# A change to a kernel

A Trainium2 kernel in raw Bass. Each change is traced through the code before it is run; then its result is given, and at the end why.

## The inputs

From the reference program:

~~~python
D_MODEL = 2048
BATCH = 1
SEQ = 256
DEPTH = 1
DEC_BATCH = 8
DEC_SEQ = 16
PAST_LEN = 128
CHUNK = 64
HEAD_DIM = 128
FOX_HEADS = 8
FOX_WIDTH = FOX_HEADS * HEAD_DIM
GDN_HEADS = 8
GDN_DK = 128
GDN_DV = 128
GDN_QK_WIDTH = GDN_HEADS * GDN_DK
GDN_V_WIDTH = GDN_HEADS * GDN_DV
GDN_CONV_CH = 2 * GDN_QK_WIDTH + GDN_V_WIDTH
CONV_W = 4
MIX_WIDTH = FOX_WIDTH + GDN_V_WIDTH
IN_SPLITS = (FOX_WIDTH, FOX_WIDTH, FOX_WIDTH, FOX_HEADS,
             GDN_QK_WIDTH, GDN_QK_WIDTH, GDN_V_WIDTH, GDN_HEADS, GDN_HEADS, GDN_V_WIDTH)
IN_COLS = sum(IN_SPLITS)
QBLK = 128
D_FF = ((8 * D_MODEL + 3 * 256 - 1) // (3 * 256)) * 256
DEEPNORM_ALPHA = (2 * DEPTH) ** 0.25
DEEPNORM_BETA = (8 * DEPTH) ** -0.25
FGATE_BIAS_MEAN = 2.0
DT_MIN = 0.001
DT_MAX = 0.1
LN_EPS = 1e-5
RMS_EPS = 1e-6
L2_EPS = 1e-6
kernel_name = 'hybrid_fox_gdn_streaming_encoder_step'
~~~

The reference program's inputs, by name, type and shape:

~~~text
x_prompt: float32 [1, 256, 2048]
x_sample: float32 [8, 16, 2048]
cache_fox_k: float32 [1, 8, 128, 8, 128]
cache_fox_v: float32 [1, 8, 128, 8, 128]
cache_fox_logf: float32 [1, 8, 128, 8]
state_gdn: float32 [1, 8, 8, 128, 128]
state_gdn_conv: float32 [1, 8, 3, 3072]
ln_in_g: float32 [2048]
ln_in_b: float32 [2048]
w_in: float32 [1, 2048, 7192]
fox_f_bias: float32 [1, 8]
fox_norm_w: float32 [1, 128]
gdn_conv_w: float32 [1, 4, 3072]
gdn_a_log: float32 [1, 8]
gdn_dt_bias: float32 [1, 8]
gdn_norm_w: float32 [1, 128]
w_out: float32 [1, 2048, 2048]
ln_mix_g: float32 [1, 2048]
ln_mix_b: float32 [1, 2048]
ffn_w_gate: float32 [1, 2048, 5632]
ffn_w_up: float32 [1, 2048, 5632]
ffn_w_down: float32 [1, 5632, 2048]
ln_ffn_g: float32 [1, 2048]
ln_ffn_b: float32 [1, 2048]
~~~

## The kernel

This version passes the check below. Parts that the changes do not touch are left out, as marked.

~~~python
from contextlib import ExitStack
import numpy as np
import concourse.bass as bass
from concourse import mybir
F32 = mybir.dt.float32
F32R = mybir.dt.float32r
I32 = mybir.dt.int32
ALU = mybir.AluOpType
ACT = mybir.ActivationFunctionType
AX = mybir.AxisListType.X
P = 128
D = 2048
TT = 3
TOK = TT * P
HEADS = 8
HD = 128
NB = 8
NQ = 16
DFF = 5632
KD = D // P
CW = 512
RAW = 8
RING = 4
A_ACT, A_DVE = 3, 3
LAG = 3
SLOTS = 3
# ... lines 27 to 37 left out
G_OUT = G_GDN + HEADS * NP_IN
NCB = D // CW
OUT_LATE = 4
OUT_ORDER = [(0, k) for k in range(NP_IN - 1)] + [(1, k) for k in range(OUT_LATE)] + [(0, NP_IN - 1)] \
    + [(1, k) for k in range(OUT_LATE, NP_IN)] + [(c, k) for c in range(2, NCB) for k in range(NP_IN)]
OUT_KEPT, OUT_KEPT_FROM, OUT_KEPT_EVERY, OUT_KEPT_AT = 8, 20, 4, 3
OUT_RING = range(NP_IN - OUT_KEPT - RING, NP_IN - OUT_KEPT)
NP_OUT = NCB * NP_IN
OUT_STREAM = []
for n, (c, k) in enumerate(OUT_ORDER[:NP_OUT - OUT_KEPT]):
    OUT_STREAM.append((c, k, None))
    kept = (n - OUT_KEPT_FROM) // OUT_KEPT_EVERY
# ... lines 50 to 72 left out
C_ID, C_ONE, C_LP, C_LS, C_UP, C_US = (P * n for n in range(6))
# ... lines 74 to 90 left out
LEVEL_AT = (0, 18, 21, 24, 28, 31, 34)
LEVELS_DONE = 37
# ... lines 93 to 113 left out
class Course:
    def __init__(self, program):
        self.program, self.at = program, next(program)
    def upto(self, slot):
        while self.at is not None and (slot is None or self.at <= slot):
            self.at = next(self.program, None)
def encoder_layer(nc, x_prompt, x_sample, cache_k, cache_v, cache_logf, state_gdn, state_conv, ln_in_g, ln_in_b,
# ... lines 121 to 126 left out
    def sem(name):
        if name not in sems:
            sems[name] = top.enter_context(nc.semaphore(name))
        return sems[name]
# ... lines 131 to 136 left out
        return sem(next(name for name, steps in GATE_STEPS.items() if step in steps))
# ... lines 138 to 142 left out
    def sb(ctx, name, shape, dt=F32):
        return ctx.enter_context(nc.sbuf_tensor(name, shape, dt))
    with top:
# ... lines 146 to 153 left out
        bank = [top.enter_context(nc.psum_tensor(f"bank{n}", [P, 512], F32)) for n in range(8)]
        ident, ones = cn[:, C_ID:C_ID + P], cn[:, C_ONE:C_ONE + P]
# ... lines 156 to 173 left out
        def plain_parts(w, row, c0, slot, dmas=1):
            part = CW // dmas
# ... lines 176 to 193 left out
        def split_act(act, g0, n, i=0, per=0, width=CW):
# ... lines 195 to 198 left out
            nc.scalar.activation(w_hi[:, g % RING, 0:width], raw[:, g % RAW, 0:width], ACT.Copy).then_inc(sem("w_high"), 1)
# ... lines 200 to 204 left out
        def keep_act(act, g, kept):
            act.wait_ge(sem(f"w_loaded{g % RAW}"), landed(g, 0, 0, 0))
            nc.scalar.activation(kept_hi[:, kept, :], raw[:, g % RAW, :], ACT.Copy).then_inc(sem("w_high"), 1)
# ... lines 208 to 233 left out
        def gemm_tiles_last(pe, g0, pieces, hi, lo, k0, acc, name, block):
            def product(n, t):
                g = g0 + n
                pe.wait_ge(sem("w_split"), g + 1)
                if n == 0:
                    pe.wait_ge(sem(name + "_free"), TT * (block - 1) + t + 1)
                for j, (l, r) in enumerate(((hi, w_hi), (hi, w_lo), (lo, w_hi))):
                    last = nc.tensor.matmul(acc[t][:, :], l[:, k0 + n, t * P:(t + 1) * P], r[:, g % RING, :],
                                            start=(n == 0 and j == 0), stop=(n == pieces - 1 and j == 2))
                if t == TT - 1:
                    last.then_inc(sem("w_used"), 1)
                elif n == pieces - 1:
                    last.then_inc(sem(name + "_done"), 1)
# ... lines 247 to 269 left out
        def link(dve, ins):
            chain[0] += 1
            ins.then_inc(sem("dve_chain"), 1)
# ... lines 273 to 363 left out
        def act_block(act, g0, i, per, mixer, evac, width=CW):
# ... lines 365 to 373 left out
        def dve_block(dve, g0, i, per, mixer, width=CW):
# ... lines 375 to 381 left out
        with mid:
# ... lines 383 to 386 left out
            mixG_hi = sb(mid, "mixG_hi", [P, HEADS, TOK], F32R)
            mixG_lo = sb(mid, "mixG_lo", [P, HEADS, TOK], F32R)
# ... lines 389 to 404 left out
            gbuf = sb(mid, "gbuf", [P, TT, CW])
            with ExitStack() as ctx:
# ... lines 407 to 428 left out
                def start_pool(pool):
                    pool.dma_start(ident, const_in[:, C_ID:C_ID + P]).then_inc(sem("consts"), 16)
# ... lines 431 to 515 left out
            b3, b4, b5, b6, b7 = bank[3:8]
            def tiles(ap, n=TT):
                return ap.rearrange("p (t c) -> p t c", t=n)
# ... lines 519 to 526 left out
            with ExitStack() as ctx:
# ... lines 528 to 558 left out
                def gates_pe(pe):
# ... lines 560 to 564 left out
                    def sums(col, pairs):
                        for j, (l, r) in enumerate(pairs):
                            ins = nc.tensor.matmul(sums_ps[:, col:col + r.free_size()], l, r,
# ... lines 568 to 636 left out
                def fox_pe(pe, h, first=False):
                    later = FIRST_LATER if first else 0
                    def W(name):
                        pe.wait_ge(sem(name), h + 1)
# ... lines 641 to 689 left out
                    nc.tensor.transpose(b7[:, 0:P], sc[:, 2, 0:P], ident).then_inc(sem("f_pT_ps1"), 1)
# ... lines 691 to 710 left out
                def fox_act(act, h, first=False):
                    later = FIRST_LATER if first else 0
                    def W(name):
                        act.wait_ge(sem(name), h + 1)
# ... lines 715 to 725 left out
                    nc.scalar.activation(kcT[:, 0:512], b5[:, :], ACT.Copy).then_inc(sem("f_kcT0"), 1)
                    yield 8
                    W("f_kcT_ps1")
                    nc.scalar.activation(kcT[:, 512:], b6[:, :], ACT.Copy).then_inc(sem("f_kcT1"), 1)
# ... lines 730 to 740 left out
                    nc.scalar.activation(pT[:, 0:4, :], tiles(b6[:, :], 4), ACT.Copy).then_inc(sem("f_pT0"), 1)
# ... lines 742 to 745 left out
                def fox_dve(dve, h, first=False):
                    later = FIRST_LATER if first else 0
                    def W(name):
                        dve.wait_ge(sem(name), h + 1)
                    own = [0]
                    def after(ins):
                        own[0] += 1
                        ins.then_inc(sem("f_own"), 1)
                        dve.wait_ge(sem("f_own"), F_OWN * h + own[0])
                    def key_columns():
                        nc.vector.tensor_scalar(ncol[:].unsqueeze(2), cfox[:, :, bass.ds(h, 1)], -1.0, None, ALU.mult)
                        nc.vector.tensor_scalar(nrep[:].rearrange("p (b i) -> p b i", b=NB),
                                                ccache[:, :, bass.ds(h, 1)].broadcast_to([P, NB, NQ]), -1.0, None,
# ... lines 759 to 769 left out
                    nc.vector.tensor_copy(kT, b4[:, 0:TOK]).then_inc(sem("f_kT"), 1)
# ... lines 771 to 777 left out
                    nc.vector.tensor_tensor(fb[:, 0, :], b7[:, 0:P], cn[:, C_MP + P:C_MP + 2 * P], ALU.add)
                    nc.vector.tensor_tensor(fb[:, 1:5, :], tiles(b7[:, :], 4), tiles(cn[:, C_MP:C_MP + 4 * P], 4),
                                            ALU.add).then_inc(sem("f_fb"), 1)
                    yield 10 + later
                    W("f_sp_ps"), W("f_fb")
                    nc.vector.scalar_tensor_tensor(
                        out=sc[:, 1, :], in0=b3[:, 0:2 * P], scalar=cfox[:, 1, bass.ds(h, 1)],
                        in1=fb[:, 1:3, :].rearrange("p a c -> p (a c)"), op0=ALU.add, op1=ALU.add)
                    nc.vector.scalar_tensor_tensor(
                        out=sc[:, 0, 0:P], in0=b3[:, 2 * P:3 * P], scalar=cfox[:, 0, bass.ds(h, 1)],
                        in1=fb[:, 0, :], op0=ALU.add, op1=ALU.add)
                    yield 14 + later
                    W("f_ss_ps")
                    after(nc.vector.scalar_tensor_tensor(
                        out=sc[:, 2, :], in0=b4[:, 0:2 * P], scalar=cfox[:, 2, bass.ds(h, 1)],
                        in1=fb[:, 3:5, :].rearrange("p a c -> p (a c)"), op0=ALU.add, op1=ALU.add))
# ... lines 794 to 798 left out
                    part = bass.ds(h * (D // HEADS), D // HEADS)
                    for n, op in ((0, ALU.mult), (1, ALU.add)):
                        after(nc.vector.tensor_tensor(
                            x_res[:, :, part], x_res[:, :, part],
                            gb0w[:, n, part].unsqueeze(1).broadcast_to([P, TT, D // HEADS]), op))
# ... lines 804 to 807 left out
                    nc.vector.tensor_copy(by_parity(pm[:]), of_parity(b7[:, 0:P])).then_inc(sem("f_pT1"), 1)
                    yield 29 + later
                    W("f_o_ps"), W("f_rden")
                    for t in range(TT):
                        last = nc.vector.tensor_scalar(fo[:, t, :], b5[:, t * P:(t + 1) * P], rden[:, t:t + 1], None,
# ... lines 813 to 819 left out
                    after(nc.vector.tensor_scalar(fss[:], fss[:], 1.0 / HD, 1e-6, ALU.mult, ALU.add))
# ... lines 821 to 827 left out
                    nc.vector.scalar_tensor_tensor(
                        out=mixF_lo[:, bass.ds(h, 1), :], in0=b3[:, 0:TOK].unsqueeze(1), scalar=nwf[:],
                        in1=mixF_hi[:, bass.ds(h, 1), :], op0=ALU.mult, op1=ALU.subtract).then_inc(sem("f_mix"), 1)
                    assert own[0] == F_OWN
                def first_evac(act, t):
                    wait_acc(act, "acc", 0, t, G_FOX + NP_IN)
                    nc.scalar.activation(fbuf[:, t, :], bank[t][:, 0:3 * HD], ACT.Copy)
                    nc.scalar.activation(gate[:, t, :], bank[t][:, 3 * HD:GATES], ACT.Copy).then_inc(sem("acc_free"), 1)
                def fox_evac(act, h, t):
                    wait_acc(act, "acc", h, t, G_FOX + NP_IN * (h + 1))
                    nc.scalar.activation(fbuf[:, t, :], bank[t][:, 0:3 * HD], ACT.Copy)\
                        .then_inc(sem("acc_free"), 1)
                def gdn_evac(act, h, t):
                    wait_acc(act, "acc", HEADS + h, t, G_GDN + NP_IN * (h + 1))
                    nc.scalar.activation(gbuf[:, t, :], bank[t][:, :], ACT.Copy).then_inc(sem("acc_free"), 1)
# ... lines 843 to 852 left out
                def fox_pool(pool):
                    def load_cache(dst, src, h, name):
                        pool.dma_start(dst[:], src[0, :, :, bass.ds(h, 1), :].rearrange("b t o d -> t b (o d)"))\
                            .then_inc(sem(name), 16)
                    def store(h, last):
                        pool_wait(pool, sem("acc_free"), TT * (h + 1))
                        for part, prompt, sample in ((1, o_kp, o_ks), (2, o_vp, o_vs)):
                            c = slice(part * HD, (part + 1) * HD)
                            pool.dma_start(prompt[0, 0, :, bass.ds(h, 1), :].rearrange("(t p) o d -> p t (o d)", p=P),
                                           fbuf[:, 0:2, c]).then_inc(sem("f_stored"), 16)
                            pool.dma_start(sample[0, :, :, bass.ds(h, 1), :].rearrange("b s o d -> (b s) (o d)"),
# ... lines 864 to 905 left out
            with ExitStack() as ctx:
                early = sb(ctx, "early", [P, 3 * SEG * (NQ + 3)])
                ext = early[:].rearrange("p (a s q) -> p a s q", a=3, s=SEG)
                A, B = (early[:, n * TOK:(n + 1) * TOK].rearrange("p (t c) -> p t c", t=TT) for n in range(2))
                T = sb(ctx, "g_T", [P, TT, P])
                cv = work_a[:, 0:3 * TOK].rearrange("p (a c) -> p a c", a=3)
                gqT, gkT = cv[:, 0, :], cv[:, 1, :]
                oq = cv[:, 2, :].rearrange("p (t c) -> p t c", t=TT)
                R, vn, nv = (work_a[:, (3 + n) * TOK:(4 + n) * TOK].rearrange("p (t c) -> p t c", t=TT)
                             for n in range(3))
                ke = sb(ctx, "ke", [P, TT, HD])
                dec = sb(ctx, "dec", [P, TT, P])
                go = dec
# ... lines 919 to 922 left out
                S = work_b[:, 0:NB * HD].rearrange("p (b c) -> p b c", b=NB)
# ... lines 924 to 931 left out
                gkr = sb(ctx, "gkr", [P, 2, TT])
                nrs = sb(ctx, "nrs", [P, TT])
                npol = sb(ctx, "npol", [P, TT])
                grs = sb(ctx, "grs", [P, TT])
                zg = gbuf[:, :, 0:HD]
                cvb = (b4, b5, b3)
                lv = [cn[:, C_LV + n * P:C_LV + (n + 1) * P] for n in range(LEVELS)]
                def n_tiles(level):
# ... lines 940 to 945 stand in the diff
                    def L(name, n, per_head):
                        pe.wait_ge(sem(name), per_head * h + n)
                    yield 2
                    pe.wait_ge(sem("acc_free"), TT * (HEADS + h + 1))
                    for p, a in enumerate(GDN_KIND):
# ... lines 951 to 956 stand in the diff
                    yield 5
                    W("g_gcol")
                    for t in range(TT):
                        last = nc.tensor.transpose(tl(b7, t), gcol[:, t:t + 1].broadcast_to([P, P]), ident)
                    last.then_inc(sem("g_dec_ps"), 1)
                    yield 9
                    L("g_cv", 1, 3), W("g_mix")
                    for t in range(TT):
                        last = nc.tensor.transpose(tl(b6, t), tl(gkT, t), ident)
                    last.then_inc(sem("g_tok_ps"), 1)
                    for t in range(TT):
                        last = nc.tensor.matmul(tl(b4, t), tl(gkT, t), tl(gkT, t), start=True, stop=True)
# ... lines 969 to 971 left out
                    nc.tensor.transpose(tl(b7, 0), T[:, 0, :], ident).then_inc(sem("g_U1a_ps"), 1)
                    W("g_ke")
                    for t in (1, 2):
                        last = nc.tensor.transpose(tl(b6, t), T[:, t, :], ident)
# ... lines 976 to 978 left out
                    for t in range(TT):
                        last = nc.tensor.transpose(tl(b5, t), tl(gqT, t), ident)
                    last.then_inc(sem("g_tok_ps"), 1)
                    for n in range(1, LEVELS):
                        yield LEVEL_AT[n]
                        L("g_Ua", n, LEVELS)
                        if n == 5:
                            for t in range(TT):
                                last = nc.tensor.matmul(tl(b4, t + 1), tl(gqT, t), tl(gkT, t), start=True, stop=True)
# ... lines 988 to 990 left out
                        nc.tensor.matmul(tl(b4, 0), A[:, 0, :], U[:, 0, :], start=True, stop=True)\
                            .then_inc(sem("g_Za_ps"), 1)
                        if n > 1:
                            nc.tensor.transpose(tl(b5, 1), U[:, 0, :], ident).then_inc(sem("g_Ta_ps"), 1)
                        L("g_Ub", n, LEVELS)
                        for t in range(1, n_tiles(n)):
                            last = nc.tensor.matmul(tl(b6, t), A[:, t, :], U[:, t, :], start=True, stop=True)
                        last.then_inc(sem("g_Zb_ps"), 1)
                        if n > 1:
                            for t in range(1, n_tiles(n)):
                                last = nc.tensor.transpose(b7[:, (t - 1) * P:t * P], U[:, t, :], ident)
                            last.then_inc(sem("g_Tb_ps"), 1)
                        yield LEVEL_AT[n] + 1
# ... lines 1004 to 1008 left out
                        nc.tensor.matmul(tl(b5, 0), T[:, 0, :], Z[:, 0, :], start=True, stop=True)\
# ... lines 1010 to 1013 left out
                        for t in range(1, n_tiles(n)):
                            last = nc.tensor.matmul(tl(b7, t + 1), T[:, t, :], Z[:, t, :], start=True, stop=True)
                        last.then_inc(sem("g_UZb_ps"), 1)
                        if n == 3:
                            L("g_cv", 3, 3)
                            for t in range(TT):
                                last = nc.tensor.transpose(tl(b3, t), tl(cv[:, 2, :], t), ident)
                            last.then_inc(sem("g_tok_ps"), 1)
                        if n == 5:
# ... lines 1023 to 1025 left out
                            for m in range(2):
                                for a, j, c in pairs():
                                    last = nc.tensor.matmul(
                                        b3[c, m * P:(m + 1) * P], kqm[:, m, a * P + 32 * j:a * P + 32 * j + 32],
                                        S[:, 2 * j + a, :], start=(a == 0), stop=(a == 1))
                            last.then_inc(sem("g_ks_ps"), 1)
                        if n == 6:
                            W("g_oq2")
                            for t in range(TT):
                                last = nc.tensor.transpose(tl(b3, t), qkd[:, t, :], ident)
                            last.then_inc(sem("g_qkdT_ps"), 1)
                    yield LEVELS_DONE - 1
                    W("g_qkdT")
                    nc.tensor.matmul(tl(b3, 0), U[:, 2, :], R[:, 2, :], start=True, stop=True)\
                        .then_inc(sem("g_v2_ps"), 1)
                    yield LEVELS_DONE
                    L("g_Ua", LEVELS, LEVELS)
                    nc.tensor.matmul(tl(b6, 0), U[:, 0, :], nv[:, 0, :], start=True, stop=True)\
                        .then_inc(sem("g_v0_ps"), 1)
                    yield LEVELS_DONE + 1
                    W("g_v0")
                    nc.tensor.matmul(tl(b4, 0), ke[:, 0, :], vn[:, 0, :], start=True, stop=True)\
                        .then_inc(sem("g_S1_ps"), 1)
                    W("g_v2")
                    nc.tensor.matmul(tl(b3, 2), qkdT[:, 2, :], vn[:, 2, :], start=True, stop=True)
                    nc.tensor.matmul(tl(b3, 0), qkdT[:, 0, :], vn[:, 0, :], start=True, stop=True)
                    yield LEVELS_DONE + 2
                    W("g_S1")
# ... lines 1054 to 1081 stand in the diff
                        act.wait_ge(sem(name), h + 1)
                    def L(name, n, per_head):
                        act.wait_ge(sem(name), per_head * h + n)
                    yield 2
                    for p, a in enumerate(GDN_KIND):
                        yield 2 + p
                        L("g_raw_ps", p + 1, 3)
                        nc.scalar.activation(ext[:, a, :, 3:], cvb[p][:, 0:TOK].rearrange("p (s q) -> p s q", q=NQ),
                                             ACT.Copy).then_inc(sem("g_ext"), 1)
                        nc.scalar.activation(cv[:, a, :], cvb[p][:, 0:TOK], ACT.Copy,
                                             scale=cw[:, bass.ds((TAP - 1) * 24 + a * 8 + h, 1)])\
                            .then_inc(sem("g_tap"), 1)
                    def tanh(p):
                        L("g_sum", p + 1, 3)
                        nc.scalar.activation(cvb[p][:, 0:TOK], cv[:, GDN_KIND[p], :], ACT.Tanh, scale=0.5)\
                            .then_inc(sem("g_th"), 1)
                    def squares(p, bk, scratch):
                        L("g_tok_ps", p + 1, 3)
                        for t in range(TT):
                            last = nc.scalar.activation(scratch[:, t, :], tl(bk, t), ACT.Square,
# ... lines 1102 to 1106 left out
                    squares(0, b6, Z)
                    W("g_decin")
                    nc.scalar.activation(dec[:], dec[:], ACT.Exp).then_inc(sem("g_dec"), 1)
                    for t in range(TT):
                        last = nc.scalar.activation(ke[:, t, :], tl(b6, t), ACT.Copy, scale=eR[:, t, bass.ds(h, 1)])
# ... lines 1112 to 1116 left out
                    nc.scalar.activation(U[:, 0, :], tl(b7, 0), ACT.Copy).then_inc(sem("g_Ua"), 1)
                    W("g_U1b_ps")
                    nc.scalar.activation(U[:, 1:3, :], tiles(b6[:, P:TOK], 2), ACT.Copy).then_inc(sem("g_Ub"), 1)
                    yield 17
                    squares(1, b5, qkdT)
                    for n in range(2, LEVELS):
                        yield LEVEL_AT[n]
                        m = n_tiles(n)
                        L("g_Ta_ps", n - 1, LEVELS - 2)
                        nc.scalar.activation(T[:, 0, :], tl(b5, 1), ACT.Copy).then_inc(sem("g_Ta"), 1)
                        L("g_Tb_ps", n - 1, LEVELS - 2)
                        nc.scalar.activation(T[:, 1:m, :], tiles(b7[:, 0:(m - 1) * P], m - 1), ACT.Copy)\
                            .then_inc(sem("g_Tb"), 1)
                        if n == 2:
                            yield LEVEL_AT[n] + 1
                            tanh(2)
                    def decays(streams):
                        for b in streams:
                            last = nc.scalar.activation(S[:, b, :], S[:, b, :], ACT.Copy,
                                                        scale=eL[:, 2 + b, bass.ds(h, 1)])
                        return last
                    yield LEVELS_DONE - 2
# ... lines 1139 to 1141 left out
                    nc.scalar.activation(qkdT[:], tiles(b3[:, 0:TOK]), ACT.Copy).then_inc(sem("g_qkdT"), 1)
                    act.wait_ge(sem("g_rows_out"), 16 * (NB + 1) * (h + 1))
                    nc.scalar.activation(zg, gbuf[:, :, 3 * HD:], ACT.Tanh, scale=0.5).then_inc(sem("g_thz"), 1)
                    yield LEVELS_DONE + 1
                    W("g_S1_ps")
                    nc.scalar.activation(S1[:], b4[:, 0:P], ACT.Copy).then_inc(sem("g_S1"), 1)
                    decays(range(2, 5))
                    yield LEVELS_DONE + 4
# ... lines 1150 to 1156 stand in the diff
                    def W(name):
                        dve.wait_ge(sem(name), h + 1)
                    def L(name, n, per_head):
                        dve.wait_ge(sem(name), per_head * h + n)
                    own = [0]
                    def after(ins):
                        own[0] += 1
                        ins.then_inc(sem("g_own"), 1)
                        L("g_own", own[0], G_OWN)
                    def col(x, t):
                        return x[:, t, bass.ds(h, 1)]
                    yield 0
                    V.tensor_scalar(gcol[:].unsqueeze(2), Gc[:, :, bass.ds(h, 1)], -1.0, None, ALU.mult)\
                        .then_inc(sem("g_gcol"), 1)
                    def conv(p, rows):
# ... lines 1172 to 1174 left out
                        for r in rows:
                            w = cw[:, bass.ds(r * 24 + a * 8 + h, 1)]
                            ins = V.scalar_tensor_tensor(out=out, in0=ext[:, a, :, r:r + NQ], scalar=w, in1=out,
                                                         op0=ALU.mult, op1=ALU.add)
                            if r < TAP - 2:
                                after(ins)
                            else:
                                ins.then_inc(sem("g_sum"), 1)
                    def silu(p):
                        a = GDN_KIND[p]
                        L("g_th", p + 1, 3)
                        V.scalar_tensor_tensor(out=cv[:, a, :], in0=cvb[p][:, 0:TOK], scalar=1.0, in1=cv[:, a, :],
                                               op0=ALU.add, op1=ALU.mult).then_inc(sem("g_cv"), 1)
# ... lines 1188 to 1192 left out
                    for t in range(TT):
                        m = C_MP if t < 2 else C_MS
                        ins = V.scalar_tensor_tensor(out=dec[:, t, :], in0=tl(b7, t), scalar=col(Gc, t),
                                                     in1=cn[:, m + P:m + 2 * P], op0=ALU.add, op1=ALU.add)
                    ins.then_inc(sem("g_decin"), 1)
# ... lines 1198 to 1201 left out
                    after(V.tensor_scalar(nss[:, 1, :], nss[:, 1, :], 4e-6, None, ALU.add))
                    after(V.reciprocal(rec[:], nss[:, 1, :]))
                    after(V.tensor_tensor(gkr[:].unsqueeze(3), gk[:, :, :, bass.ds(h, 1)],
                                          rec[:].unsqueeze(1).broadcast_to([P, 2, TT]).unsqueeze(3), ALU.mult))
                    W("g_dec"), W("g_kk_ps")
                    for t in range(TT):
                        ins = V.scalar_tensor_tensor(out=A[:, t, :], in0=tl(b4, t), scalar=gkr[:, 0, t:t + 1],
                                                     in1=dec[:, t, :], op0=ALU.mult, op1=ALU.mult)
                    after(ins)
                    after(V.tensor_tensor(B, A, lv[0].unsqueeze(1).broadcast_to([P, TT, P]), ALU.mult))
                    V.tensor_tensor(T[:], ident.unsqueeze(1).broadcast_to([P, TT, P]), B, ALU.subtract)\
                        .then_inc(sem("g_T1"), 1)
                    yield 12
# ... lines 1215 to 1221 stand in the diff
                        L("g_Zb_ps", n, LEVELS - 1)
                        V.tensor_tensor(Z[:, 1:m, :], tiles(b6[:, P:m * P], m - 1),
                                        lv[n].unsqueeze(1).broadcast_to([P, m - 1, P]), ALU.mult)\
                            .then_inc(sem("g_Zb"), 1)
                        yield LEVEL_AT[n] + 1
                        L("g_UZa_ps", n, LEVELS - 1), L("g_Ua", n, LEVELS)
                        V.tensor_tensor(U[:, 0, :], U[:, 0, :], tl(b5, 0), ALU.subtract).then_inc(sem("g_Ua"), 1)
                        L("g_UZb_ps", n, LEVELS - 1), L("g_Ub", n, LEVELS)
                        V.tensor_tensor(U[:, 1:m, :], U[:, 1:m, :], tiles(b7[:, 2 * P:(m + 1) * P], m - 1), ALU.subtract)\
# ... lines 1231 to 1235 left out
                        if n == 3:
                            rsqrt(nrs[:], nss[:, 1, :], npol[:], after)
                            after(V.tensor_tensor(nrs[:].unsqueeze(2), nrs[:].unsqueeze(2), bhalf[:, :, bass.ds(h, 1)],
                                                  ALU.mult))
                        if n == 4:
                            L("g_tok_ps", 3, 3)
                            for t in range(TT):
                                ins = V.tensor_scalar(nv[:, t, :], tl(b3, t), nrs[:, t:t + 1], None, ALU.mult)
                            ins.then_inc(sem("g_nv"), 1)
                            L("g_ss", 2, 2)
                            after(V.tensor_scalar(floor[:], nss[:, 0, :], 1e-6 * HD, 4e-12 * HD, ALU.mult, ALU.add))
                        if n == 5:
                            W("g_qk_ps")
                            V.tensor_tensor(qkd[:], tiles(b4[:, P:4 * P]), dec[:], ALU.mult).then_inc(sem("g_qkd"), 1)
                            W("g_ks_ps")
                            V.scalar_tensor_tensor(out=R[:, 2, :], in0=tl(b3, 0), scalar=gkr[:, 1, 2:3],
                                                   in1=nv[:, 2, :], op0=ALU.mult, op1=ALU.add)
                            V.tensor_scalar(oq[:, 2, :], tl(b3, 1), col(eG, 2), None, ALU.mult)\
                                .then_inc(sem("g_oq2"), 1)
                    yield LEVELS_DONE
                    W("g_v2_ps")
# ... lines 1257 to 1263 stand in the diff
                    V.tensor_scalar(oq[:, 1, :], b5[:, P:2 * P], col(eG, 1), None, ALU.mult).then_inc(sem("g_R1"), 1)
                    yield LEVELS_DONE + 4
# ... lines 1266 to 1271 stand in the diff
                    assert own[0] == G_READ
                    for t in range(TT):
                        ins = V.scalar_tensor_tensor(out=R[:, t, :], in0=go[:, t, :], scalar=1.0, in1=go[:, t, :],
                                                     op0=ALU.mult, op1=ALU.mult, accum_out=gss[:, t:t + 1])
                    after(ins)
                    after(V.scalar_tensor_tensor(out=gss[:], in0=gss[:], scalar=1.0 / HD, in1=floor[:], op0=ALU.mult,
                                                 op1=ALU.add))
                    rsqrt(grs[:], gss[:], pol[:], after)
                    W("g_zg")
                    for t in range(TT):
                        ins = V.scalar_tensor_tensor(out=go[:, t, :], in0=go[:, t, :], scalar=grs[:, t:t + 1],
                                                     in1=zg[:, t, :], op0=ALU.mult, op1=ALU.mult)
# ... lines 1284 to 1299 stand in the diff
                def gdn_pool(pool, h):
                    G = nc.gpsimd
                    def W(name):
                        pool_wait(pool, sem(name), h + 1)
                    for p, a in enumerate(GDN_KIND):
                        pool_wait(pool, sem("g_ext"), 3 * h + p + 1)
                        if p == 0:
                            G.memset(ext[:, :, 0, 0:3], 0.0)
                        G.tensor_copy(ext[:, a, 1:2 * P // NQ, 0:3], ext[:, a, 0:2 * P // NQ - 1, NQ:NQ + 3])
                        G.tensor_copy(ext[:, a, 2 * P // NQ:, 0:3],
                                      cprev[:, bass.ds(a * 8 + h, 1), :].rearrange("p o (b r) -> p (o b) r", r=3))\
                            .then_inc(sem("g_pre"), 1)
                    pool_wait(pool, sem("acc_free"), TT * (HEADS + h + 1))
                    pool.dma_start(o_cp[0, 0].rearrange("r (a g c) -> r a g c", a=3, c=HD)[:, :, bass.ds(h, 1), :]
                                   .rearrange("r a o c -> r a (o c)"),
                                   gbuf[P - 3:P, 1, 0:3 * HD].rearrange("p (a c) -> p a c", a=3))\
                        .then_inc(sem("g_rows_out"), 16)
                    for b in range(NB):
                        pool.dma_start(
                            o_cs[0, b].rearrange("r (a g c) -> r a g c", a=3, c=HD)[:, :, bass.ds(h, 1), :]
                            .rearrange("r a o c -> r a (o c)"),
                            gbuf[(b + 1) * NQ - 3:(b + 1) * NQ, 2, 0:3 * HD].rearrange("p (a c) -> p a c", a=3))\
                            .then_inc(sem("g_rows_out"), 16)
                    pool_wait(pool, sem("zeros"), 2)
                    for m, x in enumerate((gkT, gqT)):
                        pool_wait(pool, sem("g_cv"), 3 * h + m + 1)
                        G.tensor_copy(by_parity(kqm[:, m, :]), of_parity(tl(x, 2))).then_inc(sem("g_kqm"), 1)
                    W("g_v2")
# ... lines 1328 to 1337 stand in the diff
                def store_state(eng, h):
                    eng.wait_ge(sem("g_state"), h + 2)
                    eng.dma_start(o_sp[0, 0, bass.ds(h, 1)].rearrange("o k v -> (o k) v"), S1[:])\
                        .then_inc(sem("g_S_out"), 16)
                    eng.dma_start(o_ss[0, :, bass.ds(h, 1)].rearrange("b o k v -> k b (o v)"), S[:])\
                        .then_inc(sem("g_S_out"), 16)
                def next_state(eng, n, h):
                    if n == STORE_AT:
# ... lines 1346 to 1349 left out
                def gdn_sp(sp):
# ... lines 1351 to 1358 left out
                    for n, (c, k, _) in enumerate(OUT_STREAM):
# ... lines 1360 to 1367 left out
                def gdn_stage_pool(pool):
                    for n, v in enumerate((ln_mix_g, ln_mix_b)):
# ... lines 1370 to 1373 left out
                def gdn_stage_act(act):
# ... lines 1375 to 1378 left out
                    mixer = Course(gdn_act(act, HEADS - 1))
                    for n in range(NP_OUT - A_ACT):
                        mixer.upto(SLOTS * n + SLOTS - 1)
                        kept = OUT_STREAM[n + A_ACT][2]
                        if kept is None:
                            split_act(act, G_OUT + A_ACT, n)
                        else:
                            keep_act(act, G_OUT + A_ACT + n, OUT_KEPT_AT + kept)
                OUT_BANKS = (("acc", ACC, 2 * HEADS), ("accb", (b3, b4, b7), 0))
                def out_evac(dve, c, t):
                    name, banks, blk = OUT_BANKS[c % 2]
                    if c == NCB - 1:
# ... lines 1391 to 1393 left out
                    xs = x_res[:, t, bass.ds(c * CW, CW)]
                    nc.vector.scalar_tensor_tensor(out=xs, in0=xs, scalar=ALPHA, in1=banks[t][:, :], op0=ALU.mult,
                                                   op1=ALU.add).then_inc(sem(name + "_free"), 1)
# ... lines 1397 to 1400 left out
                def gdn_stage_dve(dve):
                    dve.sem_inc(sem("g_state"), 1)
                    dve.sem_inc(sem("g_mix"), 1)
# ... lines 1404 to 1407 left out
                    mixer = Course(gdn_dve(dve, HEADS - 1))
                    for n in range(NP_OUT - A_DVE):
                        mixer.upto(SLOTS * n + SLOTS - 1)
                        kept = OUT_STREAM[n + A_DVE][2]
                        if kept is None:
                            split_dve(dve, G_OUT + A_DVE, n)
                        else:
                            keep_dve(dve, G_OUT + A_DVE + n, OUT_KEPT_AT + kept)
# ... lines 1416 to 1421 left out
                def gdn_stage_pe(pe):
# ... lines 1423 to 1425 left out
                    mixer = Course(gdn_pe(pe, HEADS - 1))
                    def product(c, k, t):
                        n = OUT_AT[c, k]
                        g, kept = G_OUT + n, OUT_STREAM[n][2]
                        name, banks, blk = OUT_BANKS[c % 2]
                        hi, lo = (mixF_hi, mixF_lo) if k < HEADS else (mixG_hi, mixG_lo)
                        pe.wait_ge(sem("w_split"), g + 1)
                        if k == 0:
                            if c != 1:
                                pe.wait_ge(sem(name + "_free"), TT * (blk + c // 2 - 1) + t + 1)
                            elif t == 0:
                                pe.wait_ge(sem("g_own"), G_OWN * (HEADS - 1) + G_READ)
                            elif t == 1:
                                pe.wait_ge(sem("g_S1_new"), HEADS)
                            else:
                                pe.wait_ge(sem("g_state"), HEADS + 1)
                        if k >= HEADS:
                            pe.wait_ge(sem("g_mix"), k - HEADS + 2)
                        high, less = (w_hi[:, g % RING, :], w_lo[:, g % RING, :]) if kept is None else \
                            (kept_hi[:, OUT_KEPT_AT + kept, :], kept_lo[:, OUT_KEPT_AT + kept, :])
                        for j, (l, r) in enumerate(((hi, high), (hi, less), (lo, high))):
                            last = nc.tensor.matmul(banks[t][:, :], l[:, k % HEADS, t * P:(t + 1) * P], r,
                                                    start=(k == 0 and j == 0), stop=(k == NP_IN - 1 and j == 2))
                        if k == NP_IN - 1 and (t < TT - 1 or c == NCB - 1):
                            last.then_inc(sem(name + "_done"), 1)
                        elif t == TT - 1 and kept is None:
# ... lines 1452 to 1458 stand in the diff
                    for t in range(TT):
                        for n, k in enumerate(range(OUT_RING[0], NP_IN)):
                            product(NCB - 1, k, t)
                            if n == EARLY_TURN_AT and t > 0:
                                early_turn_pe(pe, t - 1)
        BLK_MIX = 2 * HEADS + NCB // 2
        with ExitStack() as ctx:
            hT_hi = sb(ctx, "hT_hi", [P, KH, TOK], F32R)
            hT_lo = sb(ctx, "hT_lo", [P, KH, TOK], F32R)
            with ExitStack() as hidden:
                sg = sb(hidden, "sg", [P, TT, CW])
                hb = sb(hidden, "hb", [P, TT, CW])
                xt = sb(hidden, "xt", [P, 2, TOK])
                gbq = sb(hidden, "gbq", [P, 2, CW])
            gb_last = sb(ctx, "gb_last", [P, 2, D])
            def ln1_pool(pool):
                for q in range(QUARTERS):
# ... lines 1476 to 1479 left out
                    for n, v in enumerate((ln_mix_g, ln_mix_b)):
# ... lines 1481 to 1488 left out
                    for t in range(TT):
# ... lines 1490 to 1492 left out
                        nc.gpsimd.tensor_tensor(x, x, gbq[:, 1, :], ALU.add).then_inc(sem("x_whole"), 1)
# ... lines 1494 to 1515 left out
            def ln1_dve(dve):
                for t in range(TT):
                    out_evac(dve, NCB - 1, t)
                    link(dve, out_stats(dve, NCB - 1, t))
# ... lines 1520 to 1522 left out
                    elif t == 1:
# ... lines 1524 to 1540 left out
            def ln1_pe(pe):
                def product(n, t):
                    g = G_UP0 + n
                    pe.wait_ge(sem("w_split"), g + 1)
                    pe.wait_ge(sem("n_low"), KD + EARLY * t + n + 1 if n < EARLY else ln_count(1, n))
                    if n == 0:
                        pe.wait_ge(sem("acc_free"), TT * (BLK_MIX - 1) + t + 1)
                    for j, (l, r) in enumerate(((aT_hi, w_hi), (aT_hi, w_lo), (aT_lo, w_hi))):
                        last = nc.tensor.matmul(ACC[t][:, :], l[:, n, t * P:(t + 1) * P], r[:, g % RING, :],
                                                start=(n == 0 and j == 0), stop=(n == NP_IN - 1 and j == 2))
                    if t == TT - 1:
                        last.then_inc(sem("w_used"), 1)
                    elif n == NP_IN - 1:
                        last.then_inc(sem("acc_done"), 1)
                for t in range(TT):
                    for n in range(EARLY):
                        product(n, t)
# ... lines 1558 to 1561 left out
                for n in range(EARLY, NP_IN):
                    for t in range(TT):
                        product(n, t)
                        if t == 1 and n + 2 < KD:
                            ln_turn_pe(pe, 1, n + 2)
            def stream(g0, i):
                return (g0 + 2 * NP_IN * i, 0, 0) if isinstance(i, int) else (g0, i, 2 * NP_IN)
            def gate_block(j0):
                return BLK_MIX + j0 + (NCB if j0 else 0)
# ... lines 1571 to 1580 left out
            def hidden_pe(pe, j, last=False):
                for t in range(TT):
# ... lines 1583 to 1585 left out
                    for k in range(4):
                        ins = nc.tensor.transpose(bank[6 + t % 2][:, k * P:(k + 1) * P],
                                                  hb[:, t, k * P:(k + 1) * P], ident)
                    ins.then_inc(sem("h_ps"), 1)
# ... lines 1590 to 1592 left out
            def hidden_act(act, i, j):
                for t in range(TT):
                    yield HIDDEN_AT[t]
                    act.wait_ge(sem("h_ps"), TT * j + t + 1)
                    nc.scalar.activation(hT_hi[:, bass.ds(4 * i, 4), t * P:(t + 1) * P], four(bank[6 + t % 2]),
                                         ACT.Copy).then_inc(sem("h_hi"), 1)
            def hidden_dve(dve, i, j):
                for t in range(TT):
                    yield HIDDEN_AT[t]
                    dve.wait_ge(sem("h_hi"), TT * j + t + 1)
                    ks, cs = bass.ds(4 * i, 4), slice(t * P, (t + 1) * P)
# ... lines 1604 to 1613 left out
            def up_dve(dve, g0, j0, i):
                j = j0 + i
                for t in range(TT):
                    dve.wait_ge(sem("sg_tanh"), TT * j + t + 1)
                    nc.vector.scalar_tensor_tensor(out=sg[:, t, :], in0=sg[:, t, :], scalar=1.0,
                                                   in1=bank[t][:, :], op0=ALU.add, op1=ALU.mult)\
# ... lines 1620 to 1631 left out
            def splits_beside(split, eng, ahead, g, pieces, i=0, per=0, course=None, end=None):
                for n in range(pieces):
                    if course is not None:
                        course.upto(SLOTS * n + SLOTS - 1)
                    if end is None or g + ahead + n < end:
                        split(eng, g + ahead, n, i, per)
                if course is not None:
                    course.upto(None)
            def dn1_split_act(act, n):
                kept = DN1_ORDER[n][2]
# ... lines 1642 to 1645 left out
            def dn1_split_dve(dve, n):
                kept = DN1_ORDER[n][2]
# ... lines 1648 to 1651 left out
            def dn1_product(pe, c, k, t):
                n = DN1_AT[c, k]
                g, kept = G_DN1 + n, DN1_ORDER[n][2]
# ... lines 1655 to 1720 left out
            def ffn_dve(dve):
# ... lines 1722 to 1742 left out
                for n in range(len(DN1_ORDER)):
# ... lines 1744 to 1746 left out
                    c, k, kept = DN1_ORDER[n]
# ... lines 1748 to 1776 left out
        with ExitStack() as ctx:
# ... lines 1778 to 1788 left out
            def end_dve(dve):
                c, blk = NCB - 1, BLK_DN[1] + NCB - 1
                dve.wait_ge(sem("gb_in"), 64)
                for t in range(TT):
                    units = ((t, q) for q in range(QUARTERS))
                    def between_units(ins):
                        ins.then_inc(sem("dve_chain"), 1)
# ... lines 1796 to 1806 left out
                    for r in range(QUARTERS * t, QUARTERS * t + QUARTERS):
                        _, x, cs = quarter(r)
                        dve.wait_ge(sem("y_centred"), r + 1)
                        nc.vector.scalar_tensor_tensor(out=x, in0=x, scalar=rstd[:, t:t + 1], in1=gb_last[:, 1, cs],
                                                       op0=ALU.mult, op1=ALU.add).then_inc(sem("y_whole"), 1)
# ... lines 1812 to 1870 left out
~~~

## The check

Each version is built for the chip and then run in the instruction-level simulator with its race detector on. The run must end, and the outputs must be finite and agree with the reference within bounds. A version can fail by a data race, a semaphore race, a deadlock, NaN or inf, wrong values, a read of memory that it has not written, or a refusal by the build. The simulator fills memory that was never written with NaN and refuses most reads of bytes that still belong to an earlier tile.

## Change 1, to the kernel above

~~~diff
--- before.py
+++ after.py
@@ -940,6 +940,14 @@
                     return TT if (1 << level) < NQ else 2
                 def tl(x, t, c=P):
                     return x[:, t * c:(t + 1) * c]
+                def last_head(h):
+                    return isinstance(h, int)
+                def stream_banks(h):
+                    if last_head(h):
+                        return (b7, 0), (b5, 0), (b7, 2 * P), (b5, 2 * P)
+                    return (b7, 0), (b5, 0), (b6, 0), (b4, P)
+                def turn_bank(h):
+                    return b6 if last_head(h) else b3
                 def gdn_pe(pe, h):
                     def W(name):
                         pe.wait_ge(sem(name), h + 1)
@@ -951,6 +959,8 @@
                         yield 2 + p
                         if p == 0:
                             W("g_state")
+                        if p == 2:
+                            W("g_mix")
                         for t in range(TT):
                             last = nc.tensor.transpose(tl(cvb[p], t), gbuf[:, t, a * HD:(a + 1) * HD], ident)
                         last.then_inc(sem("g_raw_ps"), 1)
@@ -1054,28 +1064,34 @@
                     nc.tensor.matmul(b5[:, 0:P], tl(gkT, 1), S1[:], start=True, stop=True)
                     nc.tensor.matmul(b5[:, P:2 * P], tl(gqT, 1), S1[:], start=True, stop=True)\
                         .then_inc(sem("g_ks1_ps"), 1)
+                    spread = stream_banks(h)
                     def streams(j):
-                        rows = slice(32 * j, 32 * j + 32)
-                        return nc.tensor.matmul((b7, b5)[j % 2][:, j // 2 * 2 * P:(j // 2 + 1) * 2 * P], ke[rows, 2, :],
+                        rows, (bk, c) = slice(32 * j, 32 * j + 32), spread[j]
+                        return nc.tensor.matmul(bk[:, c:c + 2 * P], ke[rows, 2, :],
                                                 vm[rows].rearrange("p a c -> p (a c)"), start=True, stop=True)
                     yield LEVELS_DONE + 4
                     L("g_Ub", LEVELS, LEVELS), W("g_R1")
                     nc.tensor.matmul(tl(b6, 0), U[:, 1, :], R[:, 1, :], start=True, stop=True)\
                         .then_inc(sem("g_v1_ps"), 1)
                     yield LEVELS_DONE + 5
-                    W("g_vm")
-                    streams(0), streams(1)
+                    if last_head(h):
+                        W("g_vm")
+                        streams(0), streams(1)
                     W("g_v1")
                     nc.tensor.matmul(tl(b3, 1), qkdT[:, 1, :], vn[:, 1, :], start=True, stop=True)\
                         .then_inc(sem("g_o_ps"), 1)
                     nc.tensor.matmul(b4[:, 0:P], ke[:, 1, :], vn[:, 1, :], start=True, stop=True)\
                         .then_inc(sem("g_S2_ps"), 1)
-                    W("g_S2_ps")
+                    if last_head(h):
+                        W("g_S2_ps")
+                    else:
+                        W("g_vm")
+                        streams(0), streams(1)
                     streams(2), streams(3).then_inc(sem("g_Ss_ps"), 1)
                     yield LEVELS_DONE + 10
                     W("g_o")
                     for t in range(TT):
-                        last = nc.tensor.transpose(tl(b6, t), go[:, t, :], ident)
+                        last = nc.tensor.transpose(tl(turn_bank(h), t), go[:, t, :], ident)
                     last.then_inc(sem("g_oT_ps"), 1)
                 def gdn_act(act, h):
                     def W(name):
@@ -1150,7 +1166,7 @@
                     decays(range(5, NB)).then_inc(sem("g_Sdec"), 1)
                     yield 48
                     W("g_oT_ps")
-                    nc.scalar.activation(mixG_hi[:, bass.ds(h, 1), :], b6[:, 0:TOK].unsqueeze(1), ACT.Copy,
+                    nc.scalar.activation(mixG_hi[:, bass.ds(h, 1), :], turn_bank(h)[:, 0:TOK].unsqueeze(1), ACT.Copy,
                                          scale=nwg2[:]).then_inc(sem("g_mix_hi"), 1)
                 def gdn_dve(dve, h):
                     V = nc.vector
@@ -1215,7 +1231,7 @@
                     silu(1)
                     conv(2, range(1))
                     for n in range(1, LEVELS):
-                        yield LEVEL_AT[n]
+                        yield LEVEL_AT[n] - (n == 1)
                         m = n_tiles(n)
                         L("g_Za_ps", n, LEVELS - 1)
                         V.tensor_tensor(Z[:, 0, :], tl(b4, 0), lv[n], ALU.mult).then_inc(sem("g_Za"), 1)
@@ -1257,7 +1273,7 @@
                     V.tensor_copy(vn[:, 2, :], tl(b3, 0)).then_inc(sem("g_v2"), 1)
                     W("g_v0_ps")
                     V.tensor_copy(vn[:, 0, :], tl(b6, 0)).then_inc(sem("g_v0"), 1)
-                    yield LEVELS_DONE + 2
+                    yield LEVELS_DONE + 1
                     W("g_ks1_ps")
                     V.scalar_tensor_tensor(out=R[:, 1, :], in0=b5[:, 0:P], scalar=gkr[:, 1, 1:2], in1=nv[:, 1, :],
                                            op0=ALU.mult, op1=ALU.add)
@@ -1266,6 +1282,9 @@
                     W("g_v1_ps")
                     V.tensor_copy(vn[:, 1, :], tl(b6, 0)).then_inc(sem("g_v1"), 1)
                     yield LEVELS_DONE + 5
+                    W("g_thz")
+                    V.scalar_tensor_tensor(out=zg, in0=zg, scalar=1.0, in1=gbuf[:, :, 3 * HD:], op0=ALU.add,
+                                           op1=ALU.mult).then_inc(sem("g_zg"), 1)
                     W("g_o_ps"), W("g_oq2")
                     V.tensor_copy(go[:, 0, :], tl(b3, 0))
                     after(V.tensor_tensor(go[:, 1:3, :], oq[:, 1:3, :], tiles(b3[:, P:3 * P], 2), ALU.add))
@@ -1284,16 +1303,18 @@
                     ins.then_inc(sem("g_o"), 1)
                     yield LEVELS_DONE + 8
                     W("g_S2_ps"), W("g_S1")
+                    if not last_head(h):
+                        W("g_Ss_ps")
                     V.scalar_tensor_tensor(out=S1[:], in0=S1[:], scalar=eL[:, 1, bass.ds(h, 1)], in1=b4[:, 0:P],
                                            op0=ALU.mult, op1=ALU.add).then_inc(sem("g_S1_new"), 1)
                     W("g_Ss_ps"), W("g_Sdec")
-                    for v, bk in enumerate((b7, b5)):
-                        part = S.rearrange("p (u v w) c -> p u v (w c)", u=2, v=2)[:, :, v, :]
-                        ins = V.tensor_tensor(part, part, tiles(bk[:, :], 2), ALU.add)
+                    for j, (bk, c) in enumerate(stream_banks(h)):
+                        part = S[:, 2 * j:2 * j + 2, :].rearrange("p w c -> p (w c)")
+                        ins = V.tensor_tensor(part, part, bk[:, c:c + 2 * P], ALU.add)
                     ins.then_inc(sem("g_state"), 1)
                     yield 48
                     W("g_mix_hi")
-                    V.scalar_tensor_tensor(out=mixG_lo[:, bass.ds(h, 1), :], in0=b6[:, 0:TOK].unsqueeze(1),
+                    V.scalar_tensor_tensor(out=mixG_lo[:, bass.ds(h, 1), :], in0=turn_bank(h)[:, 0:TOK].unsqueeze(1),
                                            scalar=nwg2[:], in1=mixG_hi[:, bass.ds(h, 1), :], op0=ALU.mult,
                                            op1=ALU.subtract).then_inc(sem("g_mix"), 1)
                     assert own[0] == G_OWN
@@ -1328,10 +1349,6 @@
                     G.tensor_tensor(vm, vn[:, 2, :].unsqueeze(1).broadcast_to([P, 2, HD]),
                                     parity[:].unsqueeze(2).broadcast_to([P, 2, HD]), ALU.mult)\
                         .then_inc(sem("g_vm"), 1)
-                    W("g_thz")
-                    G.tensor_scalar(zg, zg, 1.0, None, ALU.add).then_inc(sem("g_zg1"), 1)
-                    W("g_zg1")
-                    G.tensor_tensor(zg, zg, gbuf[:, :, 3 * HD:], ALU.mult).then_inc(sem("g_zg"), 1)
                 def load_state(eng, h):
                     eng.dma_start(S[:], state_gdn[0, :, bass.ds(h, 1)].rearrange("b o k v -> k b (o v)"))\
                         .then_inc(sem("g_S_in"), 16)
@@ -1452,7 +1469,13 @@
                             kept_next = n + 1 < NP_OUT and OUT_STREAM[n + 1][2] is not None
                             last.then_inc(sem("w_used"), 2 if kept_next else 1)
                     for n, (c, k, kept) in enumerate(OUT_STREAM):
-                        if kept is None and not (c == NCB - 1 and k in OUT_RING):
+                        if c == 1 and k < OUT_LATE:
+                            if k == 0:
+                                for t in range(TT):
+                                    for late in range(OUT_LATE):
+                                        product(c, late, t)
+                                        mixer.upto(SLOTS * n + OUT_LATE * t + late)
+                        elif kept is None and not (c == NCB - 1 and k in OUT_RING):
                             for t in range(TT):
                                 product(c, k, t)
                                 mixer.upto(SLOTS * n + t)
~~~

### Trace

1. Hunks in order.
- `last_head`, `stream_banks`, `turn_bank`: an int `h` gets streams in b7/b5 and turn in b6; any other gets b7, b5, b6[0:256], b4[128:384] and turn in b3.
- PE: new `W("g_mix")` at p == 2, before transposes into b3.
- PE: `streams(j)` takes its bank from `spread`; the `g_vm` wait and streams 0 and 1 move later for loop heads, and `W("g_S2_ps")` stays only for the int head.
- PE, ACT, DVE: `go` transposes and both `mixG` reads use `turn_bank(h)`.
- DVE: level 1 starts at slot 17, `R1` at slot 38.
- DVE takes over `zg`; Pool loses it with its `g_thz` and `g_zg1` waits.
- DVE: `W("g_Ss_ps")` before the S1 update for loop heads; state adds go per stream.
- Final PE: c = 1, k = 0..3 run tile by tile at stream index 15.

2. Do the int-head banks keep their old meaning? Old j = 0,1,2,3 gave b7[0:256], b5[0:256], b7[256:512], b5[256:512]; `spread` gives the same. The old DVE view paired b7 with S 0,1 and 4,5, and b5 with S 2,3 and 6,7. The new `S[:, 2 * j:2 * j + 2, :]` gives 0,1 / 2,3 / 4,5 / 6,7 for j = 0..3. Each operand is [P, 256] fp32, with one PSUM input. The mapping agrees for both choices.

3. Are the loop head's four stream banks free? b7: level 6's subtraction was its last reader, and `L("g_Ub", LEVELS, LEVELS)` is waited at slot 41. b5: R1 and oq1 read it, and `W("g_R1")` is waited. b6: `vn[:, 1, :]` reads it, and `W("g_v1")` precedes all streams now. b4: qkd read columns 128:512, and at n == 6 PE waits `g_oq2`, a later DVE instruction; the S1 copy on ACT is covered by `W("g_S1")`. All four are closed.

4. Why did `W("g_S2_ps")` exist, and does its absence hurt? `streams(0)` uses rows 0..31 and `streams(2)` rows 64..95. For the int head both write b7, and the Trainium skill's PSUM page says different row tiles writing one bank collide, queue order not preventing it. The int head keeps the wait. A loop head's four streams go to four banks, so no two 32-row tiles share one.

5. One pair remains in a loop head: the S2 matmul, `ke[:, 1, :]` over 128 rows, writes b4[0:128], and `streams(3)`, rows 96..127, writes b4[128:384] with no semaphore between. Are these different row tiles? The measured collision concerns disjoint row tiles of one tiling mode. Here the full-array product occupies row group 3 itself, and two streams stand between. Columns are disjoint and S2 is a finished single-product group, so `start=True` clears bits that nobody needs. The Trainium skill gives no collision for this pair; some risk stays.

6. Can DVE read b4 while PE writes it? The S1 update reads b4[0:128]. With only `g_S2_ps` it would meet `streams(3)`, but the added `if not last_head(h): W("g_Ss_ps")` waits for the last stream. For the int head no stream touches b4. PE needs nothing from that DVE step before `g_Ss_ps`, so no cycle forms.

7. Is b3 safe as turn bank? PE waits `g_o`, which DVE raises after `go` was read from b3. ACT reads b3 after `g_oT_ps`, DVE after `g_mix_hi`. The next head writes b3 at p == 2. `g_mix` starts at 1 through `dve.sem_inc(sem("g_mix"), 1)` and gains one per head: head 0 needs 1, head 3 needs 4, head 7 needs 8, that is all seven earlier ones. b4 and b5 in the next head come after `W("g_state")`; b7 at slot 5 follows `g_gcol`, later on DVE than `g_state`; b6 is held by `W("g_mix")` at slot 9.

8. Does the new wait at slot 4 hang? DVE raises `g_mix` of head h at its end, needing ACT's turn copy and PE's slot 47 of head h, all earlier in program order. It closes.

9. `zg` on DVE: (zg + 1) * gbuf[3HD:] equals the two Pool steps. All are SBUF fp32. `g_thz` covers the tanh, itself behind `g_rows_out`, so the row DMAs have read the overwritten columns. DVE then waits `g_zg` before using it. The instruction does not pass through `after`, so G_READ and G_OWN hold. Readers of gbuf finish before `g_o`. The next gdn evacuation placement is in omitted lines.

10. What went with Pool's `g_thz` wait? Its next work waits `g_ext` of the next head, raised by ACT after that. Its vm write waits `g_v2` of the next head, which follows the earlier stream matmuls on PE. Nothing printed leans on the removed wait.

11. Earlier DVE slots: at n = 5 DVE runs slot 17 before splitting piece 8, with pieces up to 7 split. It waits for PE slot 18, after piece 6 tile 0. Slot 38 runs at n = 12 with pieces up to 14 split; it waits PE slot 39, after piece 13 tile 0, which needs ACT's slot 38, also with 14 split. No cycle.

12. Final block. Stream indices 15..18 hold (1,0)..(1,3); index 19 is (0,15). PE at index 15 needs `w_split` up to G_OUT + 19. Piece 18 is split by DVE at n = 15 after slots up to 47. Those need PE up to slot 42 (`g_Ss_ps`), done since PE reached 44 after piece 14. ACT's slots up to 47 need no PE slot above 42 either. The ring of 4 holds pieces 15..18 together, requiring only piece 14 used. First trip t = 0 writes b3 after `g_own` at G_READ; slots 45..48 run between products, so `go` is turned into b6 there. t = 1 needs `g_S1_new` 8 for b4, t = 2 needs `g_state` 9 for b7; both are raised at DVE slot 45, before split 18.

13. Counts: `w_used` rises at t = 2 for each of late 0..3, the same total and order. Piece 19's split waits for piece 15, reached after t = 2; DVE slot 48 at n = 16 needs ACT's turn copy and PE slot 47, passed during t = 0. `product(0, 15, t)` needs `g_mix` 9, given there. Each bank starts with k = 0, j = 0, so accumulation is right; k = 1..3 at their own indices are skipped, so nothing doubles.

14. Weighing: no printed line shows a fault. The riskiest access is `streams(3)` into b4 beside S2 and the S1 read; `W("g_Ss_ps")` closes the read, and the shared row group answers the write pair. The forecast is a pass.

Verdict before the run: it passes the check (chance of passing: 80 in 100).

### Result

The version passed the check. It also gave the right result on a Trainium2 chip.

## Why change 1 passed

A near version failed with a data race:

~~~text
PsumBankConflict: PSUM bank conflict (core 0): DVE READ(bank4) and the earlier PE WRITE(bank4) both use PSUM bank 4, partitions 0-31, and nothing orders them: the earlier instruction is PE instruction #2019 and engine DVE is only synchronized with PE instructions through #2015.
Prior Instruction I-8314 :  PE Matmult out=[dt.float32@bank4_set+128:[[512, 128], [1, 256]]] in=[dt.float32@work_b_set+197632:[[2048, 32], [1, 256]], dt.float32@ke_set+37120:[[384, 32], [1, 128]]] start_tensor_calc=True stop_tensor_calc=True tile_size=(32, 128) tile_position=(96, 0)  update:S[g_Ss_ps]++1
[cut]
~~~

From that version to this one:

~~~diff
--- before.py
+++ after.py
@@ -1304,4 +1304,6 @@
                     yield LEVELS_DONE + 8
                     W("g_S2_ps"), W("g_S1")
+                    if not last_head(h):
+                        W("g_Ss_ps")
                     V.scalar_tensor_tensor(out=S1[:], in0=S1[:], scalar=eL[:, 1, bass.ds(h, 1)], in1=b4[:, 0:P],
                                            op0=ALU.mult, op1=ALU.add).then_inc(sem("g_S1_new"), 1)
~~~

The riskiest new access is `streams(3)` in a loop head. `stream_banks` sends it to `(b4, P)`, columns 128 to 383, while DVE's S1 update reads `b4[:, 0:P]`. Columns are disjoint, but the Trainium skill's PSUM page says two engines collide by bank and quadrant, whatever the columns, and that the chip raises an error instead of stalling.

`W("g_S2_ps")` orders DVE only behind the S2 product. The four stream products follow it on PE.

The near version lacked `if not last_head(h):` / `W("g_Ss_ps")` before that update. Its message names a DVE read of bank 4 against PE instruction #2019, whose output is `bank4_set+128` with 256 elements, `tile_position=(96, 0)` and update `S[g_Ss_ps]`. That is `streams(3)`. DVE was synchronized through #2015, four instructions earlier, which fits S2 followed by streams 0, 1, 2 and 3.

The added wait is on the increment that #2019 itself carries, so the read starts after it. No cycle arises, because PE needs nothing of that DVE step before raising `g_Ss_ps`. The int head needs no such wait: its streams go to b7 and b5. The deciding rule comes from the message and agrees with the skill page.

The trace in hindsight. The forecast was right. Step 6 decided it: it named the b4 read, the stream it would meet and the line that closes it, which the near version's message confirms.

Step 5 is false where it says "two streams stand between". In a loop head `streams(0)`, `streams(1)` and `streams(2)` all stand between S2 and `streams(3)`, so the number is three, in line with #2015 and #2019.

Step 5 also left open the S2 write and the `streams(3)` write into b4. The checker accepted that pair and the chip gave the right result, so the doubt did not become a fault here; no general rule follows. Step 9 left the next `gbuf` evacuation to omitted lines.

To carry over. When matmul outputs move into another PSUM bank, list every other engine's access to that bank, disjoint columns included. Check that its wait covers the last matmul into the bank, not only the one whose result it reads, unless PE waits for that access before the later matmuls.
